# A change to a kernel

A Trainium2 kernel in raw Bass for eight cores. Each change is traced through the code before it is run; then its result is given, and at the end why.

## The reference

~~~python
import math
import numpy as np
import jax
import jax.numpy as jnp
from jax import lax
D_MODEL = 1024
BATCH = 8
SEQ = 2048
DEPTH = 1
CHUNK = 64
HEAD_DIM = 64
D_FF = 2816
EPS = 1e-6
NEG_INF = -1e30
H_A = 8
KV_A = 2
G_A = H_A // KV_A
WINDOW_A = 128
BACK_A = WINDOW_A // CHUNK
H_B = 8
BACK_B = 8
REL_CLIP = 128
N_REL = 2 * REL_CLIP + 1
QA = H_A * HEAD_DIM
KVA = KV_A * HEAD_DIM
QB = H_B * HEAD_DIM
D_IN = QA + 2 * KVA + 3 * QB
SPLITS = (QA, QA + KVA, QA + 2 * KVA, QA + 2 * KVA + QB, QA + 2 * KVA + 2 * QB)
D_MIX = QA + QB
N_MOD = 9
kernel_name = "hybrid_chunk_causal_swa_sink_relbias_macaron"
def rms_norm(x, g):
    x32 = x.astype(jnp.float32)
    y = x32 * lax.rsqrt(jnp.mean(x32 * x32, axis=-1, keepdims=True) + EPS)
    return y.astype(x.dtype) * g
def swiglu(h, w_gate, w_up, w_down):
    return (jax.nn.silu(h @ w_gate) * (h @ w_up)) @ w_down
def chunk_band(t, n_back):
    b, s, h, d = t.shape
    n = s // CHUNK
    tc = t.reshape(b, n, CHUNK, h, d)
    tp = jnp.pad(tc, ((0, 0), (n_back, 0), (0, 0), (0, 0), (0, 0)))
    return jnp.concatenate([tp[:, j:j + n] for j in range(n_back + 1)], axis=2)
def band_distance(n_back):
    i = jnp.arange(CHUNK, dtype=jnp.int32)[:, None]
    j = jnp.arange((n_back + 1) * CHUNK, dtype=jnp.int32)[None, :]
    return n_back * CHUNK + i - j
def band_valid(n_chunks, n_back):
    kc = (jnp.arange(n_chunks, dtype=jnp.int32)[:, None] - n_back
          + jnp.arange((n_back + 1) * CHUNK, dtype=jnp.int32)[None, :] // CHUNK)
    return kc >= 0
def band_attention(q, k_band, v_band, bias, valid, sink):
    scale = q.shape[-1] ** -0.5
    s = jnp.einsum('bnqhgd,bnshd->bnhgqs', q, k_band).astype(jnp.float32) * scale
    s = jnp.where(valid[None, :, None, None, None, :], s + bias[None, None], NEG_INF)
    if sink is None:
        p = jax.nn.softmax(s, axis=-1)
    else:
        sk = sink.astype(jnp.float32)[None, None, :, :, None, None]
        m = jnp.maximum(jnp.max(s, axis=-1, keepdims=True), sk)
        e = jnp.exp(s - m)
        p = e / (jnp.sum(e, axis=-1, keepdims=True) + jnp.exp(sk - m))
    return jnp.einsum('bnhgqs,bnshd->bnqhgd', p.astype(v_band.dtype), v_band)
def alibi_slopes(n_heads):
    return jnp.asarray(np.array([2.0 ** (-8.0 * (i + 1) / n_heads) for i in range(n_heads)], dtype=np.float32))
def hybrid_mixer(h, w_in, b_in, sinks_a, rel_bias_b, g_grp_a, g_grp_b, w_out, b_out):
    b, s, _ = h.shape
    n = s // CHUNK
    proj = h @ w_in + b_in
    qa, ka, va, qb, kb, vb = jnp.split(proj, SPLITS, axis=-1)
    qa = qa.reshape(b, n, CHUNK, KV_A, G_A, HEAD_DIM)
    ka_band = chunk_band(ka.reshape(b, s, KV_A, HEAD_DIM), BACK_A)
    va_band = chunk_band(va.reshape(b, s, KV_A, HEAD_DIM), BACK_A)
    dist_a = jnp.abs(band_distance(BACK_A)).astype(jnp.float32)
    bias_a = (-alibi_slopes(H_A)[:, None, None] * dist_a[None]).reshape(KV_A, G_A, CHUNK, -1)
    oa = band_attention(qa, ka_band, va_band, bias_a, band_valid(n, BACK_A),
                        sinks_a.reshape(KV_A, G_A)).reshape(b, s, QA)
    qb = qb.reshape(b, n, CHUNK, H_B, 1, HEAD_DIM)
    kb_band = chunk_band(kb.reshape(b, s, H_B, HEAD_DIM), BACK_B)
    vb_band = chunk_band(vb.reshape(b, s, H_B, HEAD_DIM), BACK_B)
    rel_idx = jnp.clip(band_distance(BACK_B), -REL_CLIP, REL_CLIP) + REL_CLIP
    bias_b = rel_bias_b.astype(jnp.float32)[:, rel_idx][:, None]
    ob = band_attention(qb, kb_band, vb_band, bias_b, band_valid(n, BACK_B), None).reshape(b, s, QB)
    y = jnp.concatenate([rms_norm(oa, g_grp_a), rms_norm(ob, g_grp_b)], axis=-1)
    return y @ w_out + b_out
def sandwich(x, y_fn, g_pre, g_post, shift, scale, gate, weight):
    h = rms_norm(x, g_pre) * (1.0 + scale[:, None, :]) + shift[:, None, :]
    y = rms_norm(y_fn(h), g_post)
    return x + weight * gate[:, None, :] * y
def setup_inputs(seed: int = 0) -> dict:
    key = jax.random.key(seed)
    ks = jax.random.split(key, 32)
    f32 = jnp.float32
    def w(k, shape, fan_in, mult=1.0):
        return jax.random.normal(k, shape, f32) * (mult * fan_in ** -0.5)
    def gain(k, n):
        return 1.0 + 0.05 * jax.random.normal(k, (DEPTH, n), f32)
    def bias(k, n):
        return 0.02 * jax.random.normal(k, (DEPTH, n), f32)
    return {
        "x": jax.random.normal(ks[0], (BATCH, SEQ, D_MODEL), f32),
        "c": jax.random.normal(ks[1], (BATCH, D_MODEL), f32),
        "w_ada": w(ks[2], (DEPTH, D_MODEL, N_MOD * D_MODEL), D_MODEL, 0.3),
        "b_ada": bias(ks[3], N_MOD * D_MODEL),
        "g_pre_ffn1": gain(ks[4], D_MODEL),
        "w_gate1": w(ks[5], (DEPTH, D_MODEL, D_FF), D_MODEL),
        "w_up1": w(ks[6], (DEPTH, D_MODEL, D_FF), D_MODEL),
        "w_down1": w(ks[7], (DEPTH, D_FF, D_MODEL), D_FF),
        "g_post_ffn1": gain(ks[8], D_MODEL),
        "g_pre_mix": gain(ks[9], D_MODEL),
        "w_in": w(ks[10], (DEPTH, D_MODEL, D_IN), D_MODEL),
        "b_in": bias(ks[11], D_IN),
        "sinks_a": jax.random.normal(ks[12], (DEPTH, H_A), f32),
        "rel_bias_b": 0.5 * jax.random.normal(ks[13], (DEPTH, H_B, N_REL), f32),
        "g_grp_a": gain(ks[14], QA),
        "g_grp_b": gain(ks[15], QB),
        "w_out": w(ks[16], (DEPTH, D_MIX, D_MODEL), D_MIX),
        "b_out": bias(ks[17], D_MODEL),
        "g_post_mix": gain(ks[18], D_MODEL),
        "g_pre_ffn2": gain(ks[19], D_MODEL),
        "w_gate2": w(ks[20], (DEPTH, D_MODEL, D_FF), D_MODEL),
        "w_up2": w(ks[21], (DEPTH, D_MODEL, D_FF), D_MODEL),
        "w_down2": w(ks[22], (DEPTH, D_FF, D_MODEL), D_FF),
        "g_post_ffn2": gain(ks[23], D_MODEL),
    }
def reference(x, c, w_ada, b_ada, g_pre_ffn1, w_gate1, w_up1, w_down1, g_post_ffn1,
              g_pre_mix, w_in, b_in, sinks_a, rel_bias_b, g_grp_a, g_grp_b, w_out, b_out,
              g_post_mix, g_pre_ffn2, w_gate2, w_up2, w_down2, g_post_ffn2):
    bsz = c.shape[0]
    for l in range(DEPTH):
        mod = (jax.nn.silu(c) @ w_ada[l] + b_ada[l]).reshape(bsz, N_MOD, D_MODEL)
        x = sandwich(x, lambda h: swiglu(h, w_gate1[l], w_up1[l], w_down1[l]),
                     g_pre_ffn1[l], g_post_ffn1[l], mod[:, 0], mod[:, 1], mod[:, 2], 0.5)
        x = sandwich(x, lambda h: hybrid_mixer(h, w_in[l], b_in[l], sinks_a[l], rel_bias_b[l],
                                               g_grp_a[l], g_grp_b[l], w_out[l], b_out[l]),
                     g_pre_mix[l], g_post_mix[l], mod[:, 3], mod[:, 4], mod[:, 5], 1.0)
        x = sandwich(x, lambda h: swiglu(h, w_gate2[l], w_up2[l], w_down2[l]),
                     g_pre_ffn2[l], g_post_ffn2[l], mod[:, 6], mod[:, 7], mod[:, 8], 0.5)
    return x
~~~

## The kernel

This version passes the check below. Parts that the changes do not touch are left out, as marked.

~~~python
import numpy as np
from contextlib import ExitStack
import concourse.bass as bass
import concourse.mybir as mybir
from concourse.bass_utils import run_bass_kernel_spmd
F32 = mybir.dt.float32
BF16 = mybir.dt.bfloat16
AF = mybir.ActivationFunctionType
ALU = mybir.AluOpType
D = 1024
SEQ = 2048
DFF = 2816
NJ = DFF // 128
TPH = 8
NSLOT = 3
NFIRST = 7
EPS = 1e-6
NEGM = -30000.0
ENGS = ('pe', 'act', 'dve', 'pool', 'sp')
EST = {'pe': 0.2, 'act': 0.62, 'dve': 0.68, 'pool': 0.6, 'sp': 0.1}
LAT = 0.2
class Sched:
    def __init__(self):
        self.ops = {e: [] for e in ENGS}
        self.cnt = {}
        self.last_w = {}
        self.readers = {}
        self.known = {e: {} for e in ENGS}
        self.reg_prev = {}
        self.reg_cur = {}
        self.restart()
    def restart(self):
        self.t = {e: 0.0 for e in ENGS}
        self.tdma = 0.0
        self.tw = {}
        self.tr = {}
    def avail(self, eng, reads, writes):
        t = 0.0
        for k in list(reads) + list(writes):
            e, f = self.tw.get(k, (eng, 0.0))
            t = max(t, f + (0.0 if e == eng else LAT))
        for k in writes:
            for e, f in self.tr.get(k, {}).items():
                t = max(t, f + (0.0 if e == eng else LAT))
        return t
    def model(self, eng, reads, writes, dma, cost):
        t0 = max(self.t[eng], self.avail(eng, reads, writes))
        if dma is None:
# ... lines 49 to 64 left out
    def phase(self, region):
        prev = self.reg_prev.setdefault(region, {})
        cur = self.reg_cur.setdefault(region, {})
        if cur:
            self.reg_prev[region] = dict(cur)
            self.reg_cur[region] = {}
    def _need(self, eng, ev, needs):
        key, val = ev
        if self.known[eng].get(key, 0) >= val:
            return
        if needs.get(key, 0) < val:
            needs[key] = val
    def op(self, eng, fn, reads=(), writes=(), dma=None, regions=(), cost=None):
        self.model(eng, reads, writes, dma, cost)
        needs = {}
        own = ('E', eng)
        for r in reads:
            ev = self.last_w.get(r)
            if ev is not None:
                if eng == 'pe' and ev[0] == own:
                    continue
                self._need(eng, ev, needs)
        strict = eng != 'pe'
        for w in writes:
            ev = self.last_w.get(w)
            if ev is not None and (strict or ev[0] != own):
                self._need(eng, ev, needs)
            for ev in self.readers.get(w, ()):
                if strict or ev[0] != own:
                    self._need(eng, ev, needs)
        for rg in regions:
            for k, v in self.reg_prev.get(rg, {}).items():
                if k != own:
                    self._need(eng, (k, v), needs)
        for k, v in needs.items():
            self.known[eng][k] = v
        if dma is None:
            key, inc = own, 1
        else:
            key, inc = ('D', dma), 16
        val = self.cnt.get(key, 0) + inc
        self.cnt[key] = val
        ev = (key, val)
        for w in writes:
            self.last_w[w] = ev
            self.readers[w] = []
        for r in reads:
            lst = self.readers.setdefault(r, [])
            lst[:] = [e for e in lst if e[0] != key]
            lst.append(ev)
        for rg in regions:
            cur = self.reg_cur.setdefault(rg, {})
            cur[key] = max(cur.get(key, 0), val)
        self.ops[eng].append((sorted(needs.items(), key=str), fn, key, inc))
        return ev
def _win_perm():
    QA0, KA0, VA0, QB0, KB0, VB0 = 0, 512, 640, 768, 1280, 1792
    idx = []
    for g in range(4):
        for kv in range(2):
            h = kv * 4 + g
            idx += list(range(QA0 + h * 64, QA0 + (h + 1) * 64))
    idx += list(range(QB0, QB0 + 512)) + list(range(KB0, KB0 + 512)) + list(range(VB0, VB0 + 512))
    idx += list(range(KA0, KA0 + 128)) + list(range(VA0, VA0 + 128))
    return np.array(idx, dtype=np.int64)
HORDER = [0, 1, 2, 3, 4, 5, 6, 7]
# ... lines 131 to 151 left out
def build_nc(stage=3, dbg=False):
    nc = bass.Bass("TRN2", target_bir_lowering=False)
    def din(name, shape, dt=F32):
        return nc.dram_tensor(name, list(shape), dt, kind="ExternalInput")
# ... lines 156 to 174 left out
    out_d = nc.dram_tensor("out", [SEQ, D], F32, kind="ExternalOutput").ap()
    ggd = nc.dram_tensor("gg_rows", [3, 8, 128], F32, kind="Internal").ap()
    es = ExitStack()
    def sb(name, shape, dt):
        return es.enter_context(nc.sbuf_tensor(name, list(shape), dt))
    X = sb("X", [128, TPH, D], F32)
    HT = sb("HT", [128, 8, 1024], BF16)
    R1 = sb("R1", [128, 11264], F32)
    R2 = sb("R2", [128, 11264], F32)
    RING = sb("RING", [128, NSLOT, 8, 512], BF16)
    KAP = sb("KAP", [128, 512], BF16)
    KBP = sb("KBP", [128, 4, 512], BF16)
    VAP = sb("VAP", [128, 4, 130], BF16)
    VBP = sb("VBP", [128, 4, 520], BF16)
    GG = sb("GG", [128, 1024], F32)
    EA = sb("EA", [128, 2, 8, 128], BF16)
    EB = sb("EB", [128, 4, 8, 128], BF16)
    QPX = sb("QPX", [128, 1024], BF16)
    XH = sb("XH", [128, 2, 1024], F32)
    SG = sb("SG", [128, 2, 512], F32)
    COLA = sb("COLA", [128, 80], F32)
    COLB = sb("COLB", [128, 69], F32)
    MODT = COLA[:, 0:72]
    GMOD = sb("GMOD", [128, 3, 8], F32)
    IDENT = sb("IDENT", [128, 128], F32)
    IDENTB = sb("IDENTB", [128, 128], BF16)
    YB = sb("YB", [128, 1024], BF16)
    GC = sb("GC", [128, 8], F32)
    SC = sb("SC", [128, 8], BF16)
    NHALF = sb("NHALF", [128, 2], F32)
    EXPS = sb("EXPS", [128, 8], F32)
    EPSC = sb("EPSC", [128, 1], F32)
    SINK = sb("SINK", [128, 8], F32)
    ST = sb("ST", [128, 128], F32)
    BHL = sb("BHL", [128, 1664], BF16)
    ONES = sb("ONES", [128, 128], BF16)
    PSALL = es.enter_context(nc.psum_tensor("psall", [128, 8, 512], F32))
    PS = [PSALL[:, i, :] for i in range(8)]
    PSB = PSALL[:].bitcast(BF16)
    GT = YB[0:8, 0:256].bitcast(F32)
    JNK = SG[:].bitcast(BF16)[:, 0, :]
    VECA = R2[0:80, 2048:2176]
    VECB = R2[0:69, 2304:2432]
    BROW0 = R2[0:1, 0:1664]
    XHB = XH[:].bitcast(BF16)
    R1b = R1[:].bitcast(BF16)
    R2b = R2[:].bitcast(BF16)
    RINGF = RING[:].bitcast(F32).rearrange("p s k c -> p s (k c)")
    SG1B = SG[:].bitcast(BF16)[:, 1, :]
    WOUT = R1b[:, 14336:22528].rearrange("p (i k c) -> p i k c", i=2, c=512)
    ADAB = [(R1b[:, 3072:7168], range(6, 14), 0), (R1b[:, 11264:15360], range(0, 8), 1),
            (R1b[:, 7168:11264], range(14, 22), 0), (R1b[:, 18432:22528], range(14, 22), 1)]
    ADAB = [(a.rearrange("p (k c) -> p k c", c=512), [("AT", j, tb) for j in js]) for a, js, tb in ADAB]
    AT = R1b.rearrange("p (b j t) -> p b j t", b=2, t=512)
    R1R = ("R1lo", "R1hi")
    WD = R2b.rearrange("p (j t) -> p j t", t=1024)
    QAT = R2b[:, 0:4096].rearrange("p (g t) -> p g t", t=1024)
    QBT = R2b[:, 4096:8192].rearrange("p (g t) -> p g t", t=1024)
    KBT = R2b[:, 8192:12288].rearrange("p (g t) -> p g t", t=1024)
    KAT = R2b[:, 12288:13312]
    VA = R2b[:, 13312:14352].rearrange("p (t e) -> p t e", e=130)
    VB = R2b[:, 14352:18512].rearrange("p (t e) -> p t e", e=520)
    NPT = 6
    PT = [R1b[:, 11264 + i * 512:11264 + (i + 1) * 512] for i in range(NPT)]
    QAP = [R2b[:, 18512 + i * 1024:18512 + (i + 1) * 1024].rearrange("p (a g q) -> p a g q", a=2, g=4) for i in range(2)]
    QBP = [v.rearrange("p (h q) -> p h q", q=128) for v in (R2b[:, 20560:21584], QPX[:])]
    S = Sched()
    stcol = [0]
    def newst(n=1):
        c = stcol[0]
        if c + n > 128:
            c = 0
        stcol[0] = c + n
        return c
    ring_items = []
    ring_state = {'issued': 0, 'cycle': 0}
    ring_slot = []
    ring_free = [True] * 8 + [False] * 2
    def ring_pump():
        while ring_state['issued'] < len(ring_items):
            i = ring_state['issued']
            slot = ring_slot[i]
            if not ring_free[slot]:
                return
            ring_free[slot] = False
            dst, src = ring_items[i](slot)
            S.op('pool', (lambda e, dst=dst, src=src: e.dma_start(out=dst, in_=src)),
                 writes=[("ring", slot)] + slot_keys(slot), dma=("ring", slot),
                 regions=("R2",) if NSLOT <= slot < 8 else ())
            ring_state['issued'] = i + 1
            for fn in ring_after.pop(i, ()):
                fn()
    ring_after = {}
    def slot_keys(slot):
        if slot < 8:
            return []
        return ADAB[slot - 6][1]
    def ring_keys(i):
        assert ring_state['issued'] > i, (i, ring_state)
        return [("ring", ring_slot[i])] + slot_keys(ring_slot[i])
    def ring_release(i):
        ring_free[ring_slot[i]] = True
        ring_pump()
    def rbuf(slot):
        if slot < NSLOT:
            return RING[:, slot, :, :]
        if slot >= 8:
            return ADAB[slot - 6][0]
        return R2b[:, (slot - NSLOT) * 4096:(slot - NSLOT + 1) * 4096].rearrange("p (k c) -> p k c", c=512)
    def full(src):
        return lambda slot: (rbuf(slot), src)
    def part256(src):
        return lambda slot: (RING[:, slot, :, 0:256], src)
    def xpair(src):
        return lambda slot: (RINGF[:, slot, :].rearrange("p (a d) -> p a d", a=2), src)
    def plan_half(hf):
        plan = {}
        def add(tag, item, slot=None):
            plan[tag] = len(ring_items)
            ring_items.append(item)
            if slot is None:
                slot = ring_state['cycle']
                ring_state['cycle'] = (slot + 1) % NSLOT
            ring_slot.append(slot)
        def ada(i, hh, slot=None):
            add(("ada", i, hh), full(wada_d[2 * i + hh]), slot)
        for g in range(11):
            if hf == 0 and g in (8, 9):
                for n in ((0, 1, 2, 3) if g == 8 else (4, 5)):
                    ada(2 + n // 2, n % 2, 8 + n % 2)
            add(("gu", 0, g), full(wgu_d[0][g]), g if hf == 0 and 3 <= g < 8 else None)
        if hf == 0:
            for n in range(8):
                ada(5 + n // 2, n % 2)
        for tag, i in ((("win", 4, 0), 4), (("win", 3, 0), 3), (("win", 0), 0), (("win", 1), 1), (("win", 2), 2),
                       (("win", 4, 1), 4), (("win", 3, 1), 3)):
            add(tag, part256(win4_d) if i == 4 else full(win_d[i]))
        for g in range(11):
            add(("gu", 1, g), full(wgu_d[1][g]))
        for g in range(NFIRST):
            add(("gu", 1, g + 11), full(wgu_d[1][g]))
        if hf == 0:
# ... lines 317 to 321 left out
    def ps_key(i):
        return ("ps", i)
    def dma_sp(out, in_, writes, reads=(), ch=None, regions=()):
        S.op('sp', lambda e: e.dma_start(out=out, in_=in_), reads=reads, writes=writes,
             dma=ch, regions=regions)
    def x_load(t, r0, reads=()):
        dma_sp(X[:, t, :], x_d[r0:r0 + 128, :], [("X", t)], reads=reads, ch=("x", t))
    def x_first(ts):
        for t in ts:
            S.op('pool', (lambda e, t=t: e.dma_start(out=X[:, t, :], in_=x_d[t * 128:(t + 1) * 128, :])),
                 writes=[("X", t)], dma=("xf", t))
    def setup_weights():
        x_first(range(4))
        for n, (i, hh) in enumerate(((1, 0), (1, 1), (0, 0), (0, 1))):
            S.op('pool', (lambda e, n=n, i=i, hh=hh: e.dma_start(out=ADAB[n][0], in_=wada_d[2 * i + hh])),
                 writes=[("adab", n)] + ADAB[n][1],
                 dma=("adab", n))
    def setup():
        dma_sp(IDENT[:], ident_d, [("ident",)], ch=("c", 0))
# ... lines 341 to 372 left out
    MASK = QPX[:, 0:512]
    def load_tables():
        for i, (dst, src, key) in enumerate(((MASK, maskB_d, ("qbp", 1)),
                                             (EB[:].rearrange("p a h q -> p (a h q)"), rbT_d, ("eb",)),
                                             (EA[:].rearrange("p a h q -> p (a h q)"), biasA_d, ("ea",)))):
            S.op('pool', (lambda e, dst=dst, src=src: e.dma_start(out=dst, in_=src)), writes=[key], dma=("tab", i))
    def table_op(ty):
        S.op('dve', lambda e: e.scalar_tensor_tensor(
            out=EB[:, ty, :, :], in0=EB[:, ty, :, :], scalar=8.0,
            in1=MASK[:, ty * 128:(ty + 1) * 128].unsqueeze(1).broadcast_to([128, 8, 128]),
            op0=ALU.mult, op1=ALU.add), reads=[("qbp", 1), ("eb",)], writes=[("eb",)])
    def ada_mm(lhs, keys, i, hh):
        bank = 7
        def fn(e):
            ins = None
            for cc in range(4):
                for k in range(8):
                    ins = e.matmul(PS[bank][:, cc:cc + 1], lhsT=lhs[:, k, cc * 128:(cc + 1) * 128],
                                   rhs=SC[:, k:k + 1], start=(k == 0), stop=(k == 7))
            return ins
# ... lines 393 to 397 left out
    def ada_item(i, hh):
        idx = plans[0][("ada", i, hh)]
        ada_mm(rbuf(ring_slot[idx]), ring_keys(idx), i, hh)
        ring_release(idx)
    def make_gmod(s):
        S.op('dve', lambda e: e.scalar_tensor_tensor(out=GMOD[:, s, :], in0=MODT[:, (3 * s + 1) * 8:(3 * s + 1) * 8 + 8],
                                                     scalar=1.0, in1=COLB[:, 8 * s:8 * s + 8],
                                                     op0=ALU.add, op1=ALU.mult),
             reads=[("modt", 3 * s + 1, 0), ("modt", 3 * s + 1, 1), ("colb",)], writes=[("gmod", s)])
    def make_gg(s, wgt):
        gi = 3 * s + 2
        S.op('dve', lambda e: e.scalar_tensor_tensor(out=GC[:], in0=MODT[:, gi * 8:gi * 8 + 8], scalar=wgt,
                                                     in1=COLB[:, 24 + 8 * s:32 + 8 * s], op0=ALU.mult, op1=ALU.mult),
             reads=[("modt", gi, 0), ("modt", gi, 1), ("colb",)], writes=[("gc",)])
        S.op('pe', lambda e: e.transpose(out=PS[7][0:8, 0:128], in_=GC[:], identity=IDENT[:]),
             reads=[("gc",), ("ident",)], writes=[ps_key(7)])
        S.op('dve', lambda e: e.tensor_copy(out=GT, in_=PS[7][0:8, 0:128]), reads=[ps_key(7)], writes=[("yb", 0)])
        dma_sp(ggd[s], GT, [("ggd", s)], reads=[("yb", 0)], ch=("ggd", s))
    def load_gg(s):
        dma_sp(GG[:], ggd[s].rearrange("a b -> (a b)").partition_broadcast(128), [("gg",)],
               reads=[("ggd", s)], ch=("gg",))
    XBUF = [(XHB[:, 0, 0:1024], [("xh", 0)]), (XHB[:, 1, 0:1024], [("xh", 1)]),
            (YB[:], [("yb", 0), ("yb", 1)]), (SG1B, [("sg", 1)])]
    def rstd_act(c, c3):
        c2 = newst(1)
        S.op('act', lambda e: e.activation(out=ST[:, c2:c2 + 1], in_=ST[:, c:c + 1], func=AF.Sqrt, bias=EPSC[:, 0:1], scale=1.0),
             reads=[("st", c), ("epsc",)], writes=[("st", c2)])
        S.op('dve', lambda e: e.reciprocal(out=ST[:, c3:c3 + 1], in_=ST[:, c2:c2 + 1]),
             reads=[("st", c2)], writes=[("st", c3)])
    def rstd(c, c3, n=1):
        k0 = [("st", c + i) for i in range(n)]
        k1 = [("st", c3 + i) for i in range(n)]
        S.op('pool', lambda e: e.tensor_scalar(out=ST[:, c3:c3 + n], in0=ST[:, c:c + n], scalar1=EPS, scalar2=None, op0=ALU.add),
             reads=k0, writes=k1, cost=0.35)
        S.op('pool', lambda e: e.tensor_tensor(out=ST[:, c3:c3 + n], in0=ST[:, c3:c3 + n], in1=NHALF[:, 0:n], op=ALU.pow),
             reads=k1 + [("nhalf",)], writes=k1)
    def front(src, keys, xb, root=None):
        front_scale(src, keys, xb, front_square(src, keys, root or rstd))
    def front_square(src, keys, root=rstd):
        c = newst(1)
        c3 = newst(1)
        S.op('act', lambda e: e.activation(out=JNK[:], in_=src, func=AF.Square, scale=1.0 / 32, accum_out=ST[:, c:c + 1]),
             reads=keys, writes=[("sg", 0), ("st", c)], cost=1.25)
        root(c, c3)
        return c3
    def front_scale(src, keys, xb, c3):
        dst, dkeys = XBUF[xb]
        S.op('dve', lambda e: e.tensor_scalar(out=dst, in0=src, scalar1=ST[:, c3:c3 + 1], scalar2=None, op0=ALU.mult),
             reads=keys + [("st", c3)], writes=dkeys, cost=0.7)
    def mod_evac(s, k, dst, psrc, pkey, wkeys, on_act):
        rd = [pkey, ("gmod", s), ("modt", 3 * s, 0), ("modt", 3 * s, 1)]
        sh = MODT[:, 3 * s * 8 + k:3 * s * 8 + k + 1]
        if on_act:
            S.op('act', lambda e: e.activation(out=dst, in_=psrc, func=AF.Identity, bias=sh, scale=GMOD[:, s, k:k + 1]),
                 reads=rd, writes=wkeys, cost=0.38)
        else:
            S.op('dve', lambda e: e.tensor_scalar(out=dst, in0=psrc, scalar1=GMOD[:, s, k:k + 1], scalar2=sh,
                                                  op0=ALU.mult, op1=ALU.add),
                 reads=rd, writes=wkeys, cost=0.28)
    def back(s, t, xb, bank, split=True):
        src, skeys = XBUF[xb]
        where = lambda k: (bank + 1, (k - 4) * 128) if split and k >= 4 else (bank, k * 128)
        def fn(e):
            ins = None
            for k in range(8):
                bk, c0 = where(k)
                ins = e.transpose(out=PSB[:, bk, c0:c0 + 128], in_=src[:, k * 128:(k + 1) * 128],
                                  identity=IDENTB[:])
            return ins
        S.op('pe', fn, reads=skeys + [("identb",)], writes=[ps_key(bank)] + ([ps_key(bank + 1)] if split else []), cost=0.65)
        for k in range(8):
            bk, c0 = where(k)
            mod_evac(s, k, HT[:, k, t * 128:(t + 1) * 128], PSB[:, bk, c0:c0 + 128], ps_key(bk),
                     [("HT", t, k)], bk != bank)
    def start_block(s):
        for t in range(4):
            src, skeys = XBUF[t]
            front(X[:, t, :], [("X", t)], t, rstd_act)
            def fn(e, t=t, src=src):
                ins = None
                for k in range(8):
                    ins = e.transpose(out=PSB[:, k // 2, (k % 2) * 512 + t * 128:(k % 2) * 512 + (t + 1) * 128],
                                      in_=src[:, k * 128:(k + 1) * 128], identity=IDENTB[:])
                return ins
            S.op('pe', fn, reads=skeys + [("identb",)], writes=[ps_key(b) for b in range(4)])
    def start_block_evac(s):
        for k in range(8):
            mod_evac(s, k, HT[:, k, 0:512], PSB[:, k // 2, (k % 2) * 512:(k % 2) * 512 + 512], ps_key(k // 2),
                     [("HT", t, k) for t in range(4)], (k // 2) % 2 == 1)
    def postnorm_residual(t, b0, b1, final, hf):
        assert b1 == b0 + 1
        c, c3 = post_square(b0, b1)
        post_gate(t, b0, b1, c)
        post_add(t, final, hf, c3)
    def post_square(b0, b1):
        c = newst(1)
        c3 = newst(1)
        S.op('act', lambda e: e.activation(out=JNK.rearrange("p (a b) -> p a b", a=2), in_=PSALL[:, b0:b0 + 2, :],
                                           func=AF.Square, scale=1.0 / 32, accum_out=ST[:, c:c + 1]),
             reads=[ps_key(b0), ps_key(b1)], writes=[("sg", 0), ("st", c)], cost=1.25)
        rstd(c, c3)
        return c, c3
    def post_gate(t, b0, b1, c):
        xb = t % 2
        S.op('dve', lambda e: e.tensor_tensor(
            out=XH[:, xb, :].rearrange("p (a b) -> p a b", a=2), in0=PSALL[:, b0:b0 + 2, :],
            in1=GG[:].rearrange("p (a b) -> p a b", a=2), op=ALU.mult),
            reads=[ps_key(b0), ps_key(b1), ("gg",), ("st", c)], writes=[("xh", xb)], cost=1.25)
    def post_add(t, final, hf, c3):
        xb = t % 2
        S.op('dve', lambda e: e.scalar_tensor_tensor(
            out=X[:, t, :], in0=XH[:, xb, :], scalar=ST[:, c3:c3 + 1], in1=X[:, t, :], op0=ALU.mult, op1=ALU.add),
            reads=[("X", t), ("xh", xb), ("st", c3)], writes=[("X", t)], cost=1.25)
        if final:
            r0 = (hf * TPH + t) * 128
            dma_sp(out_d[r0:r0 + 128, :], X[:, t, :], writes=[], reads=[("X", t)], ch=("o", t))
            if hf == 0:
                x_load(t, (TPH + t) * 128)
    def gu_order(n):
        o = [(g, jj, 0) for g in range(n) for jj in range(2)] + [(g, jj, 1) for g in range(n) for jj in range(2)]
        return o + [(g, jj, tb) for g in range(n, 11) for jj in range(2) for tb in range(2)]
    def wd_piece(f, g):
        S.op('pool', lambda e: e.dma_start(out=WD[:, 2 * g:2 * g + 2, :], in_=wd_d[f][g]),
             writes=[("wd", g)] + ([("ring", NSLOT + g // 2)] if g < 10 else []), dma=("wd", g), regions=("R2",))
    def gu_phase(hf, f, order, hooks, after_g, wd_at):
        plan = plans[hf]
        if f == 0:
            for r in R1R:
                S.phase(r)
            if hf == 1:
                S.phase("R2")
        for q in wd_at.get(-1, ()):
            wd_piece(f, q)
        last = {}
        for i, (g, jj, tb) in enumerate(order):
            last[g] = i
        for i, (g, jj, tb) in enumerate(order):
            for h in hooks.get(i, ()):
                h()
            idx = plan[("gu", f, g)]
            g = g % 11
            rb = rbuf(ring_slot[idx])
            j = g * 2 + jj
            bG = (i % 3) * 2
            bU = bG + 1
            sgi = i % 2
            def fn(e, rb=rb, jj=jj, tb=tb, bG=bG, bU=bU):
                ins = None
                for k in range(8):
                    e.matmul(PS[bG][:], lhsT=rb[:, k, jj * 128:(jj + 1) * 128],
                             rhs=HT[:, k, tb * 512:(tb + 1) * 512], start=(k == 0), stop=(k == 7))
                for k in range(8):
                    ins = e.matmul(PS[bU][:], lhsT=rb[:, k, 256 + jj * 128:256 + (jj + 1) * 128],
                                   rhs=HT[:, k, tb * 512:(tb + 1) * 512], start=(k == 0), stop=(k == 7))
                return ins
            S.op('pe', fn, reads=ring_keys(idx) + [("HT", tb * 4 + tt, k) for tt in range(4) for k in range(8)],
                 writes=[ps_key(bG), ps_key(bU)], regions=("R2",) if NSLOT <= ring_slot[idx] < 8 else ())
            S.op('act', (lambda e, bG=bG, sgi=sgi: e.activation(out=SG[:, sgi, :], in_=PS[bG][:], func=AF.Silu)),
                 reads=[ps_key(bG)], writes=[("sg", sgi)])
            S.op('dve', (lambda e, bU=bU, sgi=sgi, j=j, tb=tb: e.tensor_tensor(
                out=AT[:, tb, j, :], in0=SG[:, sgi, :], in1=PS[bU][:], op=ALU.mult)),
                reads=[("sg", sgi), ps_key(bU)], writes=[("AT", j, tb)], regions=(R1R[tb],))
            g = order[i][0]
            if last[g] == i:
                ring_release(idx)
                for q in wd_at.get(g, ()):
                    wd_piece(f, q)
                for h in after_g.get(g, ()):
                    h()
    def down_phase(hf, final, before_post, after_post):
        for t in range(TPH):
            banks = (0, 1) if t % 2 == 0 else (2, 3)
            for hh in range(2):
                bk = banks[hh]
                if t == 0 and hh == 0:
                    for g in range(11):
                        def fn(e, t=t, hh=hh, bk=bk, g=g):
                            ins = None
                            for j in (2 * g, 2 * g + 1):
                                ins = e.matmul(PS[bk][:], lhsT=AT[:, t // 4, j, (t % 4) * 128:(t % 4 + 1) * 128],
                                               rhs=WD[:, j, hh * 512:(hh + 1) * 512], start=(j == 0), stop=(j == NJ - 1))
                            return ins
                        S.op('pe', fn, reads=[("AT", 2 * g, 0), ("AT", 2 * g + 1, 0), ("wd", g)],
                             writes=[ps_key(bk)], regions=R1R + ("R2",))
                    continue
                def fn(e, t=t, hh=hh, bk=bk):
                    ins = None
                    for j in range(NJ):
                        ins = e.matmul(PS[bk][:], lhsT=AT[:, t // 4, j, (t % 4) * 128:(t % 4 + 1) * 128],
                                       rhs=WD[:, j, hh * 512:(hh + 1) * 512], start=(j == 0), stop=(j == NJ - 1))
                    return ins
                S.op('pe', fn, reads=[("AT", j, t // 4) for j in range(NJ)] + [("wd", g) for g in range(11)],
                     writes=[ps_key(bk)], regions=R1R + ("R2",))
            before_post(t)
            postnorm_residual(t, banks[0], banks[1], final, hf)
            after_post(t)
    def mixer(hf):
# ... lines 595 to 599 left out
        def evac_T(dst, bank, bcol, wkey):
            i = ev_i[0]
            ev_i[0] += 1
            if i % 2 == 0:
                S.op('act', lambda e: e.activation(out=dst, in_=PS[bank][:], func=AF.Identity,
                                                   bias=COLB[:, bcol:bcol + 1], scale=1.0),
                     reads=[ps_key(bank), ("colb",)], writes=[wkey], regions=("R2",))
            else:
                S.op('dve', lambda e: e.tensor_scalar(out=dst, in0=PS[bank][:], scalar1=COLB[:, bcol:bcol + 1],
                                                      scalar2=None, op0=ALU.add),
                     reads=[ps_key(bank), ("colb",)], writes=[wkey], regions=("R2",))
        def proj_T(tag, g, dst3, gi, bcol, name, tb, bank):
            idx = plan[tag]
            slot = ring_slot[idx]
            def fn(e):
                ins = None
                for k in range(8):
                    ins = e.matmul(PS[bank][:], lhsT=RING[:, slot, k, g * 128:(g + 1) * 128],
                                   rhs=HT[:, k, tb * 512:(tb + 1) * 512], start=(k == 0), stop=(k == 7))
                return ins
            S.op('pe', fn, reads=ring_keys(idx) + [("HT", tb * 4 + tt, k) for tt in range(4) for k in range(8)],
                 writes=[ps_key(bank)], cost=1.73)
            dst = dst3[:, gi, tb * 512:(tb + 1) * 512] if gi is not None else dst3[:, tb * 512:(tb + 1) * 512]
            evac_T(dst, bank, bcol, (name, gi, tb))
        def proj_V(tag, t, bank):
            idx = plan[tag]
            slot = ring_slot[idx]
            def fn(e):
                for k in range(8):
                    e.matmul(PS[bank][:], lhsT=HT[:, k, t * 128:(t + 1) * 128], rhs=RING[:, slot, k, 0:512],
                             start=(k == 0), stop=False)
                return e.matmul(PS[bank][:], lhsT=ONES[:, :], rhs=BHL[:, 0:512], start=False, stop=True)
            S.op('pe', fn, reads=ring_keys(idx) + [("HT", t, k) for k in range(8)] + [("ones",), ("bhi",), ("blo",)],
                 writes=[ps_key(bank)], cost=1.95)
            S.op('act', lambda e: e.copy(out=VB[:, t, :].rearrange("p (h e) -> p h e", e=65)[:, :, 0:64],
                                         in_=PS[bank][:].rearrange("p (h d) -> p h d", d=64)),
                 reads=[ps_key(bank)], writes=[("VB", t)], regions=("R2",))
        def proj_VA(tag, t, bank):
            idx = plan[tag]
            slot = ring_slot[idx]
            def fn(e):
                for k in range(8):
                    e.matmul(PS[bank][:, 0:128], lhsT=HT[:, k, t * 128:(t + 1) * 128],
                             rhs=RING[:, slot, k, 128:256], start=(k == 0), stop=False)
                return e.matmul(PS[bank][:, 0:128], lhsT=ONES[:, :], rhs=BHL[:, 512:640], start=False, stop=True)
# ... lines 645 to 683 left out
            def fn(e):
                ins = None
                for k in range(8):
                    ins = e.matmul(PS[bank][:], lhsT=RING[:, slot, k, part * 256 + jj * 128:part * 256 + (jj + 1) * 128],
                                   rhs=HT[:, k, 0:512], start=(k == 0), stop=(k == 7))
                return ins
# ... lines 690 to 703 left out
        def ht_keys(ts):
            return [("HT", t, k) for t in ts for k in range(8)]
# ... lines 706 to 726 left out
        for m in range(TPH):
            M = hf * TPH + m
# ... lines 729 to 733 left out
        NU = len(units)
        SBANKS = (0, 1, 5)
        tyB = {0: 0, -1: 1, -2: 2, -3: 2, -4: 3}
        def kv_src(m, koff):
            mk = m + koff
            if mk >= 0:
                ka = KAT[:, mk * 128:(mk + 1) * 128]
                kb = lambda j: KBT[:, j, mk * 128:(mk + 1) * 128]
                kk = [("KAT", None, mk // 4)], [("KBT", j, mk // 4) for j in range(4)], [("VA", mk), ("vaones",)], [("VB", mk), ("vbones",)]
                return ka, kb, VA[:, mk, :], VB[:, mk, :], kk
            pk = 4 + mk
            ka = KAP[:, pk * 128:(pk + 1) * 128]
            kb = lambda j: KBP[:, j, pk * 128:(pk + 1) * 128]
            return ka, kb, VAP[:, pk, :], VBP[:, pk, :], [[("kvp", i)] for i in range(4)]
        def pads(m):
            qb_ = m % 2
            tl = slice(m * 128, (m + 1) * 128)
            qbv = QBP[qb_].rearrange("p (j r) q -> p j r q", r=2)
            for r in range(2):
                rows = slice(r * 64, r * 64 + 64)
                S.op('dve', (lambda e, r=r, rows=rows: e.tensor_copy(out=QAP[qb_][rows, r, :, :], in_=QAT[rows, :, tl])),
                     reads=[("QAT", g, m // 4) for g in range(4)], writes=[("qap", qb_)], regions=("R2",), cost=0.27)
                S.op('dve', (lambda e, r=r, rows=rows: e.tensor_copy(out=qbv[rows, :, r, :], in_=QBT[rows, :, tl])),
                     reads=[("QBT", g, m // 4) for g in range(4)], writes=[("qbp", qb_)], regions=("R2",), cost=0.27)
        def s_deps(u):
            m, kind, a, ko, x, n = units[u]
            kk = kv_src(m, ko)[4]
            return kk[0 if kind == "A" else 1] + [("qap" if kind == "A" else "qbp", m % 2)], [ps_key(SBANKS[u % 3])]
        def pv_deps(u):
            m, kind, a, ko, x, n = units[u]
            kk = kv_src(m, ko)[4]
            h0 = (8 if kind == "B" else 0) + 4 * a
            return kk[2 if kind == "A" else 3] + [("pt", u % NPT)], [ps_key(2 + i // 7) for i in (h0, h0 + 3)]
# ... lines 767 to 773 left out
                def fn(e):
                    e.matmul(PS[sb_][:], lhsT=IDENTB[:], rhs=EA[:, ko + 1, a * 4:(a + 1) * 4, :].rearrange("p h q -> p (h q)"),
                             start=True, stop=False)
                    return e.matmul(PS[sb_][:], lhsT=ka, rhs=QAP[qb_][:, a, :, :].rearrange("p g q -> p (g q)"),
                                    start=False, stop=True)
                rd = kk[0] + [("qap", qb_), ("ea",), ("identb",)]
            else:
                def fn(e):
                    ins = e.matmul(PS[sb_][:], lhsT=IDENTB[:],
                                   rhs=EB[:, tyB[ko], a * 4:(a + 1) * 4, :].rearrange("p h q -> p (h q)"),
                                   start=True, stop=False)
                    for jj in range(2):
                        j = a * 2 + jj
                        ins = e.matmul(PS[sb_][:, jj * 256:(jj + 1) * 256], lhsT=kb(j),
                                       rhs=QBP[qb_][:, 2 * j:2 * j + 2, :].rearrange("p h q -> p (h q)"),
                                       start=False, stop=(jj == 1))
                    return ins
# ... lines 791 to 797 left out
        def oslot(i, m):
            bank = 2 + i // 7
            first = (m, bank) not in started
            started.add((m, bank))
            return bank, (i % 7) * 65, first
# ... lines 803 to 807 left out
            def fn(e):
                ins = None
                for i in range(4):
                    bk, c, st_ = slots[i]
                    rhs = va[:, a * 65:(a + 1) * 65] if kind == "A" else vb[:, (4 * a + i) * 65:(4 * a + i + 1) * 65]
                    ins = e.matmul(PS[bk][:, c:c + 65], lhsT=PT[pi][:, i * 128:(i + 1) * 128], rhs=rhs, start=st_,
                                   stop=False, skip_group_check=True)
                return ins
# ... lines 816 to 840 left out
        def o_norm(m, v):
            yb = m % 2
            c3 = newst(2)
            for grp in range(2):
                S.op('act', (lambda e, grp=grp: e.activation(out=JNK[:, 0:512], in_=XH[:, yb, grp * 512:(grp + 1) * 512],
                                                             func=AF.Square, scale=512.0 ** -0.5,
                                                             accum_out=ST[:, c3 + grp:c3 + grp + 1])),
                     reads=[("xh", yb)], writes=[("sg", 0), ("st", c3 + grp)], cost=0.85)
            c5 = newst(2)
            rstd(c3, c5, 2)
            v["o"] = c5
        def o_scale(m, v):
            yb = m % 2
            c5 = v["o"]
            for grp in range(2):
                S.op('dve', (lambda e, grp=grp: e.tensor_scalar(out=YB[:, grp * 512:(grp + 1) * 512],
                                                                in0=XH[:, yb, grp * 512:(grp + 1) * 512],
                                                                scalar1=ST[:, c5 + grp:c5 + grp + 1], scalar2=None,
                                                                op0=ALU.mult)),
                     reads=[("xh", yb), ("st", c5 + grp)], writes=[("yb", grp)], cost=0.5)
        def tail_a(m, bank):
            def fn(e):
                ins = None
                for k in range(8):
                    ins = e.transpose(out=PSB[:, bank, k * 128:(k + 1) * 128],
                                      in_=YB[:, k * 128:(k + 1) * 128], identity=IDENTB[:])
                return ins
# ... lines 868 to 873 left out
        def tail_b(m):
            hold[0] = True
            for hh in range(2):
                def fn2(e, hh=hh):
                    for k in range(8):
                        e.matmul(PS[6 + hh][:], lhsT=HT[:, k, m * 128:(m + 1) * 128], rhs=WOUT[:, hh, k, :],
                                 start=(k == 0), stop=False)
                    return e.matmul(PS[6 + hh][:], lhsT=ONES[:, :], rhs=BHL[:, 640 + hh * 512:640 + (hh + 1) * 512],
                                    start=False, stop=True)
                S.op('pe', fn2, reads=[("wo", hh)] + [("HT", m, k) for k in range(8)] + [("ones",), ("bhi",), ("blo",)],
                     writes=[ps_key(6 + hh)], regions=("R1hi",), cost=1.95)
        def back2(m):
            back(2, m, m % 2, 6)
        chains = {}
        hold = [False]
# ... lines 889 to 891 left out
        def first_free(banks):
            return min(banks, key=lambda b: S.avail('pe', [], [ps_key(b)]))
# ... lines 894 to 899 left out
            def sq():
                v["q"], v["p"] = post_square(6, 7)
            def gate():
                post_gate(m, 6, 7, v["q"])
                hold[0] = False
            def fsq():
                v["f"] = front_square(X[:, m, :], fx)
# ... lines 907 to 917 left out
        def can_run(m):
            steps = chains[m]
            if steps[0][0] == 'pe' and hold[0]:
                return False
            return m - 1 not in chains or len(chains[m - 1]) <= len(steps) - 2
        def run_step(m):
            chains[m].pop(0)[2]()
            if not chains[m]:
                del chains[m]
                ready.add(m)
        def step_time(m):
            eng, deps, fn = chains[m][0]
            return S.avail(eng, *deps())
        def run_due():
            for m in sorted(chains):
                while m in chains and can_run(m) and chains[m][0][0] != 'pe':
                    if step_time(m) > max(S.t[chains[m][0][0]], S.t['pe']) + 0.05:
                        break
                    run_step(m)
        def source(u):
            for lst, ok in ((early, True), (mid, True), (gus, 3 in ready)):
                if not ok:
                    return None
                while lst and lst[0][0] is None:
                    lst.pop(0)[2]()
                if lst:
                    return lst
            return None
        def chunk(lst):
            idx, keys, fn = lst.pop(0)
            if lst is gus:
                gpos[1] += 1
            fn(first_free(cbanks))
            while lst and lst[0][0] is None:
                lst.pop(0)[2]()
            if late[0]:
                wdq[0] += 1
                if wdq[0] % 2 == 0 and wdq[0] <= 16:
                    wd_piece(1, wdq[0] // 2 - 1)
        def finish_until(mm):
            while any(m <= mm for m in chains):
                run_step([m for m in sorted(chains) if can_run(m)][0])
        pend = []
        first = {}
        for x, un in enumerate(units):
            first.setdefault(un[0], x)
        pads(0)
        pads4 = False
        ngu = 4 * NFIRST
        gpos = [None, 0]
        saved = False
        u = 0
        while u < NU or pend or chains:
            run_due()
            m = units[u][0] if u < NU else TPH
            if hf == 0 and not saved and not early and not mid:
                saved = True
                save_kv()
            if not pads4 and not early and u >= first[3]:
                pads4 = True
                pads(4)
            if u >= NU and not pend and not late[0]:
                late[0] = True
                S.phase("R2")
                cbanks[:] = [0, 1, 5, 2, 3, 4]
            cand = []
            for c in sorted(chains):
                if can_run(c) and chains[c][0][0] == 'pe':
                    cand.append((step_time(c), 0, lambda c=c: run_step(c)))
            if pend:
                def pv():
                    w = pend.pop(0)
                    if pv_unit(w):
                        mm = units[w][0]
                        finish_until(mm - 2)
                        finalize(mm)
                        chain(mm)
# ... lines 995 to 997 left out
                def su():
                    s_unit(u)
                    pend.append(u)
# ... lines 1001 to 1004 left out
            if lst and (late[0] or not hold[0]) and ring_state['issued'] > lst[0][0]:
                t = S.avail('pe', ring_keys(lst[0][0]) + lst[0][1], [ps_key(first_free(cbanks))])
                prio = 3
                if lst is gus and u < NU:
                    if gpos[1] < ngu * (u - gpos[0]) / (NU - gpos[0]):
                        prio = 1.5
                    elif gpos[1] >= ngu:
                        t += 0.8
                cand.append((t, prio, lambda: chunk(lst)))
# ... lines 1014 to 1029 left out
        load_gg(2)
        o = [(g, jj, 1) for g in range(NFIRST, NFIRST + 3) for jj in range(2)]
        o += [(10, jj, tb) for jj in range(2) for tb in range(2)]
        return o + [(g + 11, jj, 1) for g in range(NFIRST) for jj in range(2)]
    def save_kv():
        for i, (dst, src, keys) in enumerate((
                (KAP[:], KAT[:, 512:1024], [("KAT", None, 1)]),
                (KBP[:], KBT[:, :, 512:1024], [("KBT", j, 1) for j in range(4)]),
                (VAP[:], VA[:, 4:8, :], [("VA", t) for t in range(4, 8)] + [("vaones",)]),
                (VBP[:], VB[:, 4:8, :], [("VB", t) for t in range(4, 8)] + [("vbones",)]))):
            dma_sp(dst, src, [("kvp", i)], reads=keys, ch=("kv", i), regions=("R2",))
    wd_late = {7: [8], 8: [9], 9: [10]}
    def first_tiles():
        for t in range(4, 7):
            front(X[:, t, :], [("X", t)], t - 4, rstd_act)
    def hooks_first():
        def h1():
            back(0, 4, 0, 6)
            front(X[:, 7, :], [("X", 7)], 0, rstd_act)
        def gates():
            make_gg(0, 0.5)
            load_gg(0)
        a = {1: [h1], 2: [lambda: back(0, 5, 1, 6)], 3: [lambda: back(0, 6, 2, 6)], 4: [lambda: back(0, 7, 0, 6)]}
        for n, i in enumerate((12, 13, 17, 18, 22, 23)):
            a[i] = [lambda n=n: ada_item(2 + n // 2, n % 2)]
        a[11] = [lambda: wd_piece(0, 10)]
        a[14] = [gates]
        a[24] = [lambda: make_gmod(1)]
        return a
    def down_mix(hf):
        def before(t):
            if hf != 0:
                return
            ada_item(5 + t // 2, t % 2)
            if t == 1:
                make_gg(1, 1.0)
            if t == 5:
                make_gmod(2)
            if t == 7:
                make_gg(2, 0.5)
            if 3 <= t < 7:
                table_op(t - 3)
        def after(t):
            if t < TPH - 1:
                front(X[:, t, :], [("X", t)], t % 2)
            if t >= 1:
                back(1, t - 1, (t - 1) % 2, 4)
        down_phase(hf, False, before, after)
    def down_final(hf):
        def after(t):
            if hf != 0:
                return
            idx = plans[0][("xp", t // 2)]
            src = RINGF[:, ring_slot[idx], (t % 2) * 1024:(t % 2) * 1024 + 1024]
            front(src, ring_keys(idx), 2 + t % 2)
            if t % 2 == 1:
                ring_release(idx)
            if t >= 1:
                back(0, t - 1, 2 + (t - 1) % 2, 4)
        down_phase(hf, True, lambda t: None, after)
    wd_plain = {-1: [0]}
    for q in range(10):
        wd_plain[q] = [q + 1]
    setup_weights()
    setup()
    S.phase("R2")
    ring_after[plans[0][("gu", 0, 1)]] = [lambda: x_first(range(4, TPH))]
    ring_pump()
    start_block(0)
    for n, (i, hh) in enumerate(((1, 0), (1, 1), (0, 0), (0, 1))):
        ada_mm(ADAB[n][0], [("adab", n)] + ADAB[n][1], i, hh)
        if n == 1:
            make_gmod(0)
    ring_free[8] = ring_free[9] = True
    ring_pump()
    start_block_evac(0)
    first_tiles()
    for hf in range(2):
        if hf == 0:
            gu_phase(0, 0, gu_order(7), hooks_first(), {10: [load_tables]},
                     {5: [0], 6: [1, 2, 3], 7: [4, 5, 6, 7], 8: [8, 9]})
        else:
            gu_phase(1, 0, gu_order(2), {1: [lambda: back(0, 7, 3, 6)]}, {}, wd_plain)
        down_mix(hf)
        rest = mixer(hf)
        gu_phase(hf, 1, rest, {}, {}, wd_late)
        down_final(hf)
        if hf == 0:
            load_gg(0)
    sem_keys = sorted(S.cnt.keys(), key=str)
    sems = {}
    for i, k in enumerate(sem_keys):
        sems[k] = es.enter_context(nc.semaphore(f"s{i}"))
    def run_engine(e, name):
        for needs, fn, key, inc in S.ops[name]:
            for k, v in needs:
                e.wait_ge(sems[k], v)
            ins = fn(e)
            ins.then_inc(sems[key], inc)
        if name == 'sp':
            for k in sem_keys:
                e.wait_ge(sems[k], S.cnt[k])
    with nc.Block() as block:
        @block.tensor
        def _(e):
            run_engine(e, 'pe')
        @block.scalar
        def _(e):
            run_engine(e, 'act')
        @block.vector
        def _(e):
            run_engine(e, 'dve')
        @block.gpsimd
        def _(e):
            run_engine(e, 'pool')
        @block.sync
        def _(e):
            run_engine(e, 'sp')
    es.close()
    return nc
_NC_CACHE = {}
# ... lines 1151 to 1161 left out
        idx = np.clip(q_ - s_ - koff * 128, -128, 128) + 128
        for slot, h in enumerate(HORDER):
# ... lines 1164 to 1169 left out
    def cols(w, n):
        return np.ascontiguousarray(w.reshape(8, 128, w.shape[1] // n, n).transpose(2, 1, 0, 3))
    def gu(a, b):
        return np.ascontiguousarray(np.concatenate([cols(f(inp[a])[0], 256), cols(f(inp[b])[0], 256)], axis=3))
    def down(a):
        return np.ascontiguousarray(f(inp[a])[0].reshape(11, 2, 128, 1024).transpose(0, 2, 1, 3))
# ... lines 1176 to 1195 left out
def kernel(stage=3, **inputs):
    in_maps = _prep_inputs(inputs)
    if stage not in _NC_CACHE:
        _NC_CACHE[stage] = build_nc(stage)
    nc = _NC_CACHE[stage]
    res = run_bass_kernel_spmd(nc, in_maps, core_ids=list(range(8)))
    out = np.stack([np.asarray(r["out"], dtype=np.float32) for r in res.results], axis=0)
    return out
~~~

## The check

Each version is built for the chip and then run in the instruction-level simulator with its race detector on. The run must end, and the outputs must be finite and agree with the reference within bounds. A version can fail by a data race, a semaphore race, a deadlock, NaN or inf, wrong values, a read of memory that it has not written, or a refusal by the build. The simulator fills memory that was never written with NaN and refuses most reads of bytes that still belong to an earlier tile.

## Change 1, to the kernel above

~~~diff
--- before.py
+++ after.py
@@ -259,19 +259,19 @@
             ring_free[slot] = False
             dst, src = ring_items[i](slot)
             S.op('pool', (lambda e, dst=dst, src=src: e.dma_start(out=dst, in_=src)),
-                 writes=[("ring", slot)] + slot_keys(slot), dma=("ring", slot),
+                 writes=slot_keys(slot), dma=("ring", slot),
                  regions=("R2",) if NSLOT <= slot < 8 else ())
             ring_state['issued'] = i + 1
             for fn in ring_after.pop(i, ()):
                 fn()
     ring_after = {}
     def slot_keys(slot):
-        if slot < 8:
-            return []
-        return ADAB[slot - 6][1]
+        if NSLOT <= slot < 8:
+            return [("ring", slot, i) for i in range(2)]
+        return [("ring", slot)] + (ADAB[slot - 6][1] if slot >= 8 else [])
     def ring_keys(i):
         assert ring_state['issued'] > i, (i, ring_state)
-        return [("ring", ring_slot[i])] + slot_keys(ring_slot[i])
+        return slot_keys(ring_slot[i])
     def ring_release(i):
         ring_free[ring_slot[i]] = True
         ring_pump()
@@ -518,7 +518,7 @@
         return o + [(g, jj, tb) for g in range(n, 11) for jj in range(2) for tb in range(2)]
     def wd_piece(f, g):
         S.op('pool', lambda e: e.dma_start(out=WD[:, 2 * g:2 * g + 2, :], in_=wd_d[f][g]),
-             writes=[("wd", g)] + ([("ring", NSLOT + g // 2)] if g < 10 else []), dma=("wd", g), regions=("R2",))
+             writes=[("wd", g)] + ([("ring", NSLOT + g // 2, g % 2)] if g < 10 else []), dma=("wd", g), regions=("R2",))
     def gu_phase(hf, f, order, hooks, after_g, wd_at):
         plan = plans[hf]
         if f == 0:
@@ -963,7 +963,7 @@
             first.setdefault(un[0], x)
         pads(0)
         pads4 = False
-        ngu = 4 * NFIRST
+        ngu = 3 * NFIRST
         gpos = [None, 0]
         saved = False
         u = 0
@@ -1081,7 +1081,7 @@
                 return
             idx = plans[0][("xp", t // 2)]
             src = RINGF[:, ring_slot[idx], (t % 2) * 1024:(t % 2) * 1024 + 1024]
-            front(src, ring_keys(idx), 2 + t % 2)
+            front(src, ring_keys(idx), 2 + t % 2 if t < 7 else 0)
             if t % 2 == 1:
                 ring_release(idx)
             if t >= 1:
@@ -1109,7 +1109,7 @@
             gu_phase(0, 0, gu_order(7), hooks_first(), {10: [load_tables]},
                      {5: [0], 6: [1, 2, 3], 7: [4, 5, 6, 7], 8: [8, 9]})
         else:
-            gu_phase(1, 0, gu_order(2), {1: [lambda: back(0, 7, 3, 6)]}, {}, wd_plain)
+            gu_phase(1, 0, gu_order(2), {3: [lambda: back(0, 7, 0, 6)]}, {}, wd_plain)
         down_mix(hf)
         rest = mixer(hf)
         gu_phase(hf, 1, rest, {}, {}, wd_late)
~~~

### Trace

1. Hunks in order.
 - (a) `ring_pump` takes `writes=slot_keys(slot)`. `slot_keys` gives two half keys for slots 3 to 7, and `("ring", slot)` elsewhere, plus the ADAB keys for slots 8 and 9. `ring_keys` returns only `slot_keys`.
 - (b) `wd_piece` writes `("ring", NSLOT + g // 2, g % 2)` for g < 10; R2 bytes.
 - (c) `ngu` goes from 28 to 21; scheduling weights in the mixer.
 - (d) In `down_final`, `front` for t = 7 targets XBUF[0] (key `("xh", 0)`) instead of XBUF[3] (`("sg", 1)`).
 - (e) For hf = 1 the hook moves from index 1 to 3, with `back(0, 7, 0, 6)`: buffer 0, banks 6 and 7 instead of buffer 3, banks 3 and 4.

2. Hunk (a): do all slots keep a key?
 - Slot 0: `[("ring", 0)]`, as before.
 - Slot 5: `[("ring", 5, 0), ("ring", 5, 1)]`.
 - Slot 8: `[("ring", 8)]` plus `ADAB[2][1]`, the same list as the old concatenation.
 - Reads go through `ring_keys(idx)` in `gu_phase`, `proj_T`, `proj_V`, `ada_item` and `down_final`, so reader and loader use identical names. The result is a list, so `ring_keys(lst[0][0]) + lst[0][1]` still concatenates.
 - The DMA semaphore key `("D", ("ring", slot))` is unchanged. Both half keys get the same event, so a matmul on slot 5 waits for the one DMA value 16.
 - `slot_keys` is defined after `ring_pump`, but the first call is `ring_pump()` after `setup()`, when the name is bound.

3. Hunk (b): do the half keys match the bytes?
 - Piece g writes `WD[:, 2 * g:2 * g + 2, :]`, R2b columns 2048g to 2048g + 2047. Slot s covers (s − 3)·4096 onward.
 - g = 0: 0 to 2047, first half of slot 3.
 - g = 5: 10240 to 12287; slot 5 is 8192 to 12287, so this is its second half, and the key is `("ring", 5, 1)`.
 - g = 9: 18432 to 20479, second half of slot 7.
 - g = 10: 20480 to 22527, past slot 7, and takes no ring key.
 - The byte ranges match in every case.

4. Does the odd piece lose an order it needed? Formerly the even piece cleared the slot's reader list, and the odd piece waited for the even DMA, which had itself waited for the matmuls. Now each half has its own list.
 - A matmul of group 3 calls `S.op('pe', fn, reads=ring_keys(idx) + ...)`, so it enters the readers of both halves.
 - Piece 1 then finds the PE event in `self.readers.get(w, ())` and needs it, or `known['pool']` already covers it from piece 0's wait on the same queue.
 - Pieces 0 and 1 have disjoint bytes and separate semaphores `("wd", 0)` and `("wd", 1)`, so running together they share nothing.

5. Are the last readers recorded when the pieces are traced in hf = 0? The order is `gu_order(7)`: g 0 to 6 with tb 0 (i = 0 to 13), the same with tb 1 (14 to 27), then 7 to 10.
 - Piece 0 comes after the last item of g = 5 (i = 25); group 3's last read is i = 21.
 - Pieces 1, 2 and 3 come after g = 6, and touch slots 3 and 4 (last reads 21 and 23).
 - Pieces 4 to 7 come after g = 7, on slots 5 and 6 (25 and 27).
 - Pieces 8 and 9 come after g = 8, on slot 7, whose group 7 has finished.
 - Every reader is recorded earlier, so the wait exists.

6. Later pieces, f = 1 and hf = 1:
 - The half keys then hold only the previous `wd` event.
 - Readers are held by `("wd", g)`, read in `down_phase`, so a new piece waits for the old down matmuls.
 - Mixer data in the same R2 bytes is held by `regions=("R2",)` after `S.phase("R2")`, set when `late[0]` becomes true.
 - One semaphore per piece is never in flight twice, because the next use waits for PE readers that waited for the earlier value.

7. Hunk (c): can `ngu` = 21 change more than order? Its printed uses are `gpos[1] < ngu * (u - gpos[0]) / (NU - gpos[0])`, which sets `prio = 1.5`, and `elif gpos[1] >= ngu: t += 0.8`. Both choose among candidates.
 - Each chosen instruction still passes through `S.op`, which builds its waits from the order as traced.
 - The loop ends on `u < NU or pend or chains`, none of which depends on `ngu`.

8. Does a chunk count still suffice for the WD loads? In `chunk`, late chunks load pieces 0 to 7 at every second one, up to `wdq[0] <= 16`; pieces 8 to 10 come from `wd_late`.
 - A lower quota applies the 0.8 delay earlier and withdraws priority sooner, which tends to leave more chunks for the late part. That moves toward 16.
 - Extra late chunks load nothing twice, because of the `<= 16` bound.
 - The code draining what is left after the loop, and `gu_chunk`, are left out, so a hidden use of `ngu` or of the late count cannot be checked here.

9. Ring pressure with the changed pace: the ring items keep their order, and `source` takes `gus` in list order. Slots are freed as their groups finish, so a slower pace only delays `ring_pump`. A chunk is a candidate only if `ring_state['issued'] > lst[0][0]`. No circular wait appears in the printed part.

10. Hunk (d): is XH row 0 free at t = 7 of `down_final(0)`?
 - `post_gate(7, ...)` uses xb = 1. The last use of `("xh", 0)` is `post_add` of t = 6, which reads it on DVE. `front_scale` writes it on DVE with that reader's event in `needs`, since DVE is strict.
 - XBUF[0] is `XHB[:, 0, 0:1024]`, 2048 bytes inside the 4096 bytes of XH row 0, bf16, as IDENTB is. It is legal for the DVE write and the PE read.
 - In `after(7)`, `back(0, 6, 2, 4)` still reads XBUF[2], written at t = 6. `back(0, 5, 3, 4)` ran at t = 6 on XBUF[3].
 - The source ring slot is released only after `front` has recorded its reads.

11. Hunk (e): who may overwrite XBUF[0] before index 3? `gu_phase(1, 0)` writes SG, AT and PSUM, not XH. `load_gg(0)` writes GG. `wd_piece` writes R2. The next XH row 0 writer is `post_gate` at t = 0 of `down_mix(1)`, traced later and ordered by key. The old buffer SG1 would have been overwritten at i = 1 by `sgi = 1`; the new one would not.

12. Is HT for t = 7 ready in time? `gu_order(2)` starts (0,0,0), (0,1,0), (1,0,0), (1,1,0), then (0,0,1) at i = 4.
 - Items 0 to 3 read t 0 to 3 only. The hook runs before item 3, so `("HT", 7, k)` is written in the trace before the reader at i = 4, which waits on ACT and DVE. No stale read arises.

13. Banks 6 and 7: `gu_phase` uses `(i % 3) * 2` and its successor, hence 0 to 5.
 - `back` transposes k 0 to 3 into bank 6 and k 4 to 7 into bank 7, columns 0 to 511 of 1024 bf16. DVE evacuates 6 and ACT evacuates 7, one reader engine per bank, each waiting on the transpose.
 - The Trainium skill's PSUM page says any two engines on one bank and quadrant at once collide; here each bank has only the PE write followed by one waiting reader.
 - Earlier users of bank 7, such as `ada_mm` and the mixer's post steps, carry `ps_key(7)`.

14. Weighing: no fault found. The riskiest new access is an odd `wd_piece` overwriting a half of a slot while matmuls may read it; `reads=ring_keys(idx)`, listing both halves, closes it. The moved t = 7 buffer is closed by its `("xh", 0)` key and the hook at 3. The remaining doubt is the unprinted mixer tail under the new pacing. The forecast is a pass.

Verdict before the run: it passes the check (chance of passing: 90 in 100).

### Result

The version passed the check. It also gave the right result on a Trainium2 chip.

## Why change 1 passed

A near version produced NaN or inf:

~~~text
NonfiniteError: psall has 36 nan elements, 0.2197265625%
~~~

From that version to this one:

~~~diff
--- before.py
+++ after.py
@@ -1082,5 +1082,5 @@
             idx = plans[0][("xp", t // 2)]
             src = RINGF[:, ring_slot[idx], (t % 2) * 1024:(t % 2) * 1024 + 1024]
-            front(src, ring_keys(idx), 2 + t % 2)
+            front(src, ring_keys(idx), 2 + t % 2 if t < 7 else 0)
             if t % 2 == 1:
                 ring_release(idx)
@@ -1110,5 +1110,5 @@
                      {5: [0], 6: [1, 2, 3], 7: [4, 5, 6, 7], 8: [8, 9]})
         else:
-            gu_phase(1, 0, gu_order(2), {3: [lambda: back(0, 7, 3, 6)]}, {}, wd_plain)
+            gu_phase(1, 0, gu_order(2), {3: [lambda: back(0, 7, 0, 6)]}, {}, wd_plain)
         down_mix(hf)
         rest = mixer(hf)
~~~

The easiest break was the last tile of the second half, parked across the phase boundary. In `down_final(0)`, t = 7 normalises the next half's last tile, and `back` transposes it only inside `gu_phase(1, 0)`. In the kernel before the change it lay in XBUF[3], which is `SG1B`, and hook 1 ran before item 1 issued its Silu into `SG[:, sgi, :]` with sgi = 1.

The near version kept that buffer but called `back(0, 7, 3, 6)` at hook 3, after item 1 had written SG row 1. `Sched.op` orders the read after the Silu, so no race exists; the transposes simply read fp32 Silu words as bf16, and some halves can be NaN patterns. The message fits: 36 NaN at 0.2197265625% is 36 of 16384, one 128 by 128 block of `psall`. Which of the eight blocks is not named.

Here `front(src, ring_keys(idx), 2 + t % 2 if t < 7 else 0)` parks the tile in XH row 0, and `back(0, 7, 0, 6)` reads it there. At t = 7 `post_gate` uses row 1, and row 0 is next written in `down_mix(1)`. The rule is from the code: keys order accesses but do not preserve a buffer's contents.

The trace in hindsight. The forecast was right. Steps 10 to 12 decided it; step 11 even states the near version's fault: SG1 "would have been overwritten at i = 1".

Step 1 is false in "instead of buffer 3, banks 3 and 4": the signature is `back(s, t, xb, bank, split=True)`, so the old `back(0, 7, 3, 6)` already used banks 6 and 7. Only the buffer and the hook index changed. Step 13 treats banks 6 and 7 correctly. Step 10 is inexact in "with that reader's event in `needs`": `post_add` of t = 7 has already waited on `post_gate(7)`, a later DVE event, so `known['dve']` covers the reader and no new wait is added; the order holds all the same.

Steps 8 and 9 rested partly on left-out mixer lines, and step 8's "tends to" was a guess; the pass settles that doubt for `ngu` = 21, in the simulator and on the chip. The half-slot recount in steps 3 to 5 holds.

To carry over. When a change moves a read of a parked buffer later in a traced schedule, list every write to that buffer's bytes, aliases included, between the producer and the new read: a key-based scheduler will order an intervening overwrite without reporting it.
